# A change to a kernel

A Trainium2 kernel in raw Bass. Each change is traced through the code before it is run; then its result is given, and at the end why.

## The inputs

From the reference program:

~~~python
D_MODEL = 1024
BATCH = 1
SEQ = 512
DEPTH = 1
MIX_WIDTH = D_MODEL
MOBA_WIDTH = MIX_WIDTH // 2
MOBA_HEAD_DIM = 64
MOBA_HEADS = MOBA_WIDTH // MOBA_HEAD_DIM
MOBA_BLOCK = 256
MOBA_TOPK = 3
QUERY_CHUNK = 128
GDN_WIDTH = MIX_WIDTH - MOBA_WIDTH
GDN_HEAD_DIM = 128
GDN_HEADS = GDN_WIDTH // GDN_HEAD_DIM
GDN_CONV = 4
GDN_CHUNK = 64
IN_SPLITS = (MOBA_WIDTH,) * 4 + (GDN_WIDTH,) * 4 + (GDN_HEADS, GDN_HEADS)
IN_WIDTH = sum(IN_SPLITS)
RMS_EPS = 1e-6
NEG_INF = -1e30
A_HEADS = 4
A_DK = 128
A_DV = 128
A_CHUNK = 64
A_QK_W = A_HEADS * A_DK
A_V_W = A_HEADS * A_DV
B_HEADS = 8
B_KV_GROUPS = 2
B_HPG = B_HEADS // B_KV_GROUPS
B_HEAD_DIM = 64
B_Q_W = B_HEADS * B_HEAD_DIM
B_KV_W = B_KV_GROUPS * B_HEAD_DIM
CMP_LEN = 32
CMP_STRIDE = 16
CMP_HIDDEN = 256
SEL_LEN = 64
SEL_TOPK = 16
WINDOW = 512
Q_BLOCK = 128
FORCE_SCORE = 1e4
NEG = -1e30
ROPE_THETA = 500000.0
ROT_DIM = B_HEAD_DIM // 4
D_FF = 4 * D_MODEL
EPS = 1e-6
N_IN = int(sum(IN_SIZES))
def setup_inputs(seed=0):
    out = dict(first_inputs(seed))
    for name, value in second_inputs(seed + 1).items():
        if name != "x":
            out[name + "_2"] = value
    return out
def setup_inputs(seed=0):
    import zlib
    import numpy as np
    out = dict(_drawn_inputs(seed))
    spreads = {}
    factors = {'norm1_g_2': 5.4,
     'lb_param_2': 2.814,
     'hgrn_norm_g_2': 8.0,
     'cmp_pe_k_2': 8.0,
     'cmp_pe_v_2': 38.128,
     'cmp_w1_k_2': 2.87,
     'cmp_w2_k_2': 2.875,
     'norm2_g_2': 14.184,
     'final_g_2': 7.791}
    for name, (base, spread) in spreads.items():
        noise = np.random.default_rng([zlib.crc32(name.encode()), seed]).standard_normal(out[name].shape)
        drawn = base * np.exp(spread * noise) if base else spread * noise
        out[name] = __import__('jax').numpy.asarray(drawn.astype(out[name].dtype))
    for name, factor in factors.items():
        out[name] = (out[name] * factor).astype(out[name].dtype)
    return out
~~~

## The kernel

This version passes the check below. Parts that the changes do not touch are left out, as marked.

~~~python
from contextlib import ExitStack
import numpy as np
import concourse.bass as bass
from concourse import mybir
F32 = mybir.dt.float32
F32R = mybir.dt.float32r
I32 = mybir.dt.int32
ALU = mybir.AluOpType
ACT = mybir.ActivationFunctionType
AX = mybir.AxisListType.X
P = 128
T = 512
NT = T // P
D = 1024
KD = D // P
# ... lines 16 to 18 left out
H1, DH = 8, 64
HG, DG = 4, 128
N_CMP, CMP_C = 31, 32
# ... lines 22 to 64 left out
    at, out = 0, {}
# ... lines 66 to 82 left out
    row, col = np.arange(P)[:, None], np.arange(P)[None, :]
# ... lines 84 to 116 left out
def two_blocks(nc, units, consts, params, x, w_ba, norm_post, final_g, positions, pe_kv, w1_kv, w2_kv, out):
# ... lines 118 to 120 left out
    def sb(name, shape, dtype, at):
        return nc.alloc_sbuf_tensor_at(name, shape, dtype, offset=base + int(at * KB))
    with ctx:
# ... lines 124 to 128 left out
        SMALL = sb("small", [P, 384], F32, 14.5)
# ... lines 130 to 141 left out
        ident = const("ident")
# ... lines 143 to 162 left out
        for of_half, at in ((g_first, 0), (g_second, 1)):
# ... lines 164 to 175 left out
        aux = [nc.alloc_psum_tensor(f"aux{b}", [P, NC], F32) for b in range(4)]
# ... lines 177 to 190 left out
        flip_lo = sem("flip_lo")
# ... lines 192 to 210 left out
        def split_product(pe, bank, first_operand, second_operand, start, stop):
            (ah, al), (bh, bl) = first_operand, second_operand
            nc.tensor.matmul(bank, ah, bh, start=start, stop=False)
            nc.tensor.matmul(bank, ah, bl, start=False, stop=False)
            return nc.tensor.matmul(bank, al, bh, start=False, stop=stop)
        def weight_piece(pe, unit, j, b, k0, hi, lo, slab, first, last, tokens_out, halves=(0, 1)):
# ... lines 217 to 221 left out
            for kk in halves:
                k = k0 + kk
                cols = slice(b * P, (b + 1) * P)
# ... lines 225 to 246 left out
            def fill(n):
                end = min(at[0] + int(2 * n), 8 * units)
                while at[0] < end:
                    p, half = divmod(at[0], 2)
                    j, b = divmod(p, 4)
                    halves = (0, 1) if half == 0 and at[0] + 2 <= end else (half,)
                    weight_piece(pe, unit + j, j, b, 2 * j, hi, lo, slab, j == 0, j == units - 1, tokens_out, halves)
                    at[0] += len(halves)
# ... lines 255 to 260 left out
        def flip_chunk(pe, source, k, n):
            if n >= 4:
                pe.wait_ge(flip_lo, n - 3)
                pe.wait_ge(flip_hi, n - 3)
            for t in range(NT):
                done = nc.tensor.transpose(aux[k % 4][:, t * P:(t + 1) * P], source(t, k), ident)
            done.then_inc(flipped, 1)
        def flip_on_tensor(pe, source, chunks, count):
            for k in range(chunks):
                flip_chunk(pe, source, k, count + k)
        def residual_chunk(t, k):
            return X[:, t, k * P:(k + 1) * P]
        def weight_unit(pe, unit, j, hi, lo, slab, tokens_out, count):
            pe.wait_ge(flip_lo, count + 2 * j + 2)
            for b in range(4):
                weight_piece(pe, unit + j, j, b, 2 * j, hi, lo, slab, j == 0, j == UPS - 1, tokens_out)
        def opening_slab(pe, unit, slab, tokens_out, count, chunk_ready, rows):
# ... lines 278 to 280 left out
            pe.wait_ge(flip_lo, count + 2)
# ... lines 282 to 288 left out
            pe.wait_ge(flip_lo, count + KD)
            pe.wait_ge(consts_in, 16)
            pe.wait_ge(diag_ready, rows + 1)
            nc.tensor.matmul(aux[0][:], const("ones"), diag[:], start=True, stop=True).then_inc(row_summed, 1)
            weight_unit(pe, unit, 3, ht_hi, ht_lo, slab, tokens_out, count)
        def flip_hi_part(act, hi, chunks, count, weight, first=0):
            for k in range(first, chunks):
                act.wait_ge(flipped, count + k + 1)
                nc.scalar.activation(hi[:, k], aux[k % 4][:], ACT.Copy, scale=weight(k)).then_inc(flip_hi, 1)
        def flip_lo_chunk(eng, hi, lo, k, count, weight):
            eng.wait_ge(flip_hi, count + k + 1)
            nc.vector.scalar_tensor_tensor(out=lo[:, k], in0=aux[k % 4][:], scalar=weight(k),
                                           in1=hi[:, k].bitcast(F32), op0=ALU.mult,
                                           op1=ALU.subtract).then_inc(flip_lo, 1)
# ... lines 303 to 307 left out
        FLIP_A, FLIP_B = FLIP2 + KD, FLIP2 + KD + 4
# ... lines 309 to 318 left out
        def rstd_diagonal(step):
            for t in range(NT):
                done = nc.vector.tensor_scalar(diag[:, t * P:(t + 1) * P], ident, rstd[:, t:t + 1], None, ALU.mult)
# ... lines 322 to 324 left out
        def rstd_row(eng, rows):
            eng.wait_ge(row_summed, rows + 1)
            nc.vector.tensor_copy(R[:], aux[0][:]).then_inc(row_ready, 1)
            eng.wait_ge(row_ready, rows + 1)
        def small(a, n):
            return SMALL[:, a:a + n]
        ff_scale = small(348, 4)
        ss, rstd, tmp4 = small(0, 4), small(4, 4), small(8, 4)
        beta, gcol, ba, rkq, ssq = small(16, 16), small(32, 16), small(48, 32), small(80, 32), small(112, 32)
        eg, egl, dl, c_bk = small(144, 16), small(160, 16), small(176, 16), small(192, 16)
        c_kbg, c_kdec, c_rq = small(208, 16), small(224, 16), small(240, 16)
        half_ss, eps_col, deviation = small(340, 8), small(365, 1), small(366, 4)
        go_ss, go_rs, t32, nega = small(272, 16), small(288, 16), small(304, 32), small(336, 4)
        nmin, psum_, rs8 = small(0, 16), small(48, 16), small(80, 16)
# ... lines 339 to 353 left out
        def attention_on_tensor(pe, first, steps, B, score, values, fill):
            def scores(n):
# ... lines 356 to 363 left out
                score(n, B.scores[n % B.ring][:, :w], slice(t * P, (t + 1) * P), w).then_inc(scored, 1)
            def flip(n):
# ... lines 366 to 368 left out
                for j in range(n % NT + 1):
                    done = nc.tensor.transpose(B.flips[n % len(B.flips)][:, j * P:(j + 1) * P],
                                               B.pr[:, n % B.ring, j * P:(j + 1) * P], ident)
                done.then_inc(probs_flipped, 1)
            def weigh(n):
# ... lines 374 to 377 left out
                for j in range(t + 1):
                    done = nc.tensor.matmul(B.values[n % len(B.values)][:, :DH],
# ... lines 380 to 391 left out
        def attention_on_scalar(act, first, steps, B, beside):
            def move(n):
                w = (n % NT + 1) * P
                act.wait_ge(probs_flipped, first + n + 1)
                nc.scalar.activation(B.pt[:, n % 2, :w], B.flips[n % len(B.flips)][:, :w],
                                     ACT.Copy).then_inc(probs_out, 1)
            for n in range(steps + B.lag):
                if n < steps:
# ... lines 400 to 403 left out
                    nc.scalar.activation(B.pr[:, n % B.ring, :w], B.pr[:, n % B.ring, :w], ACT.Exp,
                                         scale=-1.0, bias=nmin[:, m:m + 1],
# ... lines 406 to 409 left out
        def attention_on_vector(eng, first, steps, B, step, stage, parts, opened, bias, gate, result, beside):
# ... lines 411 to 416 left out
            def negate(n):
# ... lines 418 to 422 left out
                nc.vector.tensor_tensor_reduce(
                    out=B.pr[:, n % B.ring, :w], in0=B.scores[n % B.ring][:, :w], in1=bias(n)[:, T - w:],
                    scale=1.0, scalar=3.0e38, op0=ALU.add, op1=ALU.min,
                    accum_out=nmin[:, m:m + 1]).then_inc(biased, 1)
            def finish(n):
# ... lines 428 to 435 left out
                nc.vector.scalar_tensor_tensor(out=result(n), in0=B.values[n % len(B.values)][:, :DH],
# ... lines 437 to 456 left out
        on = {n: sem(n) for n in names}
        def as_heads(bank):
            return bank[:].rearrange("p (h t) -> p h t", h=HG)
        def as_blocks(bank, rows=slice(0, P)):
            return bank[rows, 0:HG * DH].rearrange("p (h t) -> p h t", h=HG)
# ... lines 462 to 470 left out
        PB2 = sb("feature_major_2", [P, 16, T], F32, 96)
        PA2 = sb("token_major_2", [P, 3, NT, NC], F32, 128)
        VH, AG, VSW = PA2[:, 0], PA2[:, 1], PA2[:, 2]
# ... lines 474 to 481 left out
        pos = sb("positions_sb", [P, T], I32, 202)
        ks2 = sb("k_split_2", [P, 2, 2, T], F32R, 160)
        kt2 = sb("k_turned_2", [P, 2, 2, T], F32R, 136)
        kc2 = sb("cmp_tokens", [P, 2, 2, T], F32, 198)
        xc = sb("cmp_blocks", [P, 2, 2, 8, 2, CMP_C], F32, 176)
        w1 = sb("cmp_w1", [P, 2, 8, 256], F32, 96)
# ... lines 488 to 493 stand in the diff
        vcz = sb("cmp_values", [P, 2, 4, DH], F32, 134)
        lc = sb("cmp_logits", [P, NT, 8, CMP_C], F32, 184)
        pc = sb("cmp_probs", [P, NT, 8, CMP_C], F32, 188)
        pct = sb("cmp_probs_t", [P, NT, 2, P], F32, 192)
        q_st2 = [sb("q_split_even", [P, 2, T], F32R, 168), sb("q_split_odd", [P, 2, T], F32R, 128)]
        pr2 = sb("probs_2", [P, 2, T], F32, 172)
        pt2 = sb("probs_t_2", [P, 2, T], F32, 176)
        branch_banks = Banks([aux[0], aux[1]], [aux[2]], [aux[3]], pr2, pt2)
        gate_a = sb("gate_tanh_a", [P, 8, T], F32, 96)
# ... lines 503 to 511 left out
        last_y = [small(352 + t, 1) for t in range(NT)]
        c1, c2, h_ss, h_rs = small(16, 4), small(20, 4), small(32, 16), small(48, 16)
        neg_c1, decs = small(28, 4), (small(24, 4), small(12, 4))
        mn16, sm16 = small(64, 16), small(80, 16)
        names2 = ("x2_squares lb_in lb_tanh lb_done h_am gate_th h_th h_lf h_b h_exps h_tail h_et "
                 "h_kl h_ktflip h_ktm h_attn h_kv h_states h_o h_oa h_summed rot_ready rot_used roped "
                 "cmp_moved cmp_blocks hid_out hid4_ready cmp_kv cmp_z c_scores c_shift c_exp c_probs "
                 "c_flip k_split_2 c_flip_out c_values c_out sine m_merged mt_hi_s mt_lo_s x3_squares "
                 "square_s ffhi_s fflo_s x4_squares final_s final_n last_scale trig_in gate_tanh v_scaled g_silu ya_ready hid_zero ").split()
        for n in names2:
            on[n] = sem(n)
        pos_in, fin_in, pe_in, w2_in = sem("pos_in"), sem("fin_in"), sem("pe_in"), sem("w2_in")
        keys_turned = sem("keys_turned")
        w1_in = [sem(f"w1_in{j}") for j in range(2)]
        w1_used = sem("w1_used")
        CHUNKS = HG_CHUNK
        def chunked(buf):
# ... lines 529 to 535 stand in the diff
            nc.tensor.matmul(bank[:], const("rope_swap"), PB2[:, ch], start=True, stop=True)\
                .then_inc(on["rot_ready"], 1)
        def hgrn_head_on_tensor(pe, h, fill):
            KD, KT, QL, KL = (HB[f"{n}{h % 2}"] for n in ("KD", "KT", "QL", "KL"))
            fill(4)
            if h == 3:
                pe.wait_ge(on["rot_used"], 4)
# ... lines 543 to 545 left out
            for t in range(NT):
                done = nc.tensor.transpose(aux[0][:, t * P:(t + 1) * P], KL[:, t * P:(t + 1) * P], ident)
# ... lines 548 to 550 left out
            for t in range(NT):
                a, m, z = t * P, t * P + CHUNKS, (t + 1) * P
                qd = PB2[:, h]
# ... lines 554 to 581 left out
        def pe_second(pe):
            pe.wait_ge(flip_hi, FLIP2 - 2)
            pe.wait_ge(flip_lo, FLIP2 - 2)
            for t in range(NT):
                pe.wait_ge(on["post_done"], t + 1)
                for k in range(2):
                    done = nc.tensor.transpose(aux[k][:, t * P:(t + 1) * P], residual_chunk(t, k), ident)
# ... lines 589 to 591 left out
            pe.wait_ge(flip_lo, FLIP2 + 2)
# ... lines 593 to 600 left out
            pe.wait_ge(flip_lo, FLIP2 + 4)
# ... lines 602 to 605 left out
            pe.wait_ge(flip_lo, FLIP2 + 6)
            fill(4)
            pe.wait_ge(flip_lo, FLIP2 + 8)
# ... lines 609 to 612 left out
            weight_slab(pe, U_B2 + UPS, ht_hi, ht_lo, SLAB_B2 + 1, False)
            weight_slab(pe, U_AI, ht_hi, ht_lo, SLAB_AI, True)
            for b in range(4):
                pe.wait_ge(acc_out[b], SLAB_Q2)
            for h in range(HG):
                hgrn_head_on_tensor(pe, h, slab_in_pieces(pe, h * UPS + U_Q2, ht_hi, ht_lo, h + SLAB_Q2, h >= 2))
            fill = slab_in_pieces(pe, U_GATE, ht_hi, ht_lo, SLAB_GATE, False)
# ... lines 620 to 671 stand in the diff
                                                   pc[:, 2 * a + t, 4 * g:4 * g + 4], ident)
                done.then_inc(on["c_flip"], 1)
            for t in range(NT):
                pe.wait_ge(on["c_flip_out"], t // 2 + 1)
                if t >= 2:
                    pe.wait_ge(on["c_out"], t - 1)
                for g in range(2):
                    done = nc.tensor.matmul(aux[t % 2][:, g * 256:(g + 1) * 256], pct[:, t, g], vcz[:, g],
# ... lines 680 to 683 left out
            def branch_fill(n):
                for p in range(pieces_by(n - 1), pieces_by(n)):
                    if p < 48:
                        gates[p // 16](1)
                    else:
                        halves[(p - 48) // 8](1)
            def branch_values(n, j):
                a = n // STEPS * P + n // NT % 2 * DH
                return VSW[:, j, a:a + DH]
            def branch_score(n, bank, tokens, w):
                branch, group = n // STEPS, n // NT % 2
                q = q_st2[n // 8 % 2][:, group, tokens]
                nc.tensor.matmul(bank, q, ks2[:, branch, group, :w], start=True, stop=False)
                return nc.tensor.matmul(bank, q, kt2[:, branch, group, :w], start=False, stop=True)
# ... lines 698 to 700 left out
            flip_on_tensor(pe, lambda t, k: YB[:, t, k * P:(k + 1) * P], 4, FLIP_B)
            with pe.Fori(0, 2) as s:
                weight_slab(pe, s * 2 + (U_BR + 4), yb_hi, yb_lo, s + (SLAB_BR + 2), False, units=2,
                            operand=(flip_lo, FLIP_B))
# ... lines 705 to 738 left out
        def hgrn_exps_on_scalar(act, h):
# ... lines 740 to 745 left out
            nc.scalar.activation(HB[f"KD{h % 2}"][:], HB["B"][:], ACT.Exp, scale=-1.0).then_inc(on["h_exps"], 1)
# ... lines 747 to 749 left out
        def hgrn_head_on_scalar(act, h):
            act.wait_ge(on["h_ktflip"], h + 1)
            nc.scalar.activation(HB["KTM"][:], aux[0][:], ACT.Copy).then_inc(on["h_ktm"], 1)
            act.wait_ge(on["h_o"], h + 1)
            nc.scalar.activation(OA[:, :, h], aux[3][:].rearrange("p (t d) -> p t d", t=NT),
                                 ACT.Copy).then_inc(on["h_oa"], 1)
# ... lines 756 to 758 left out
        def act_second(act):
# ... lines 760 to 771 left out
            nc.scalar.activation(deviation, ss, ACT.Sqrt, scale=1.0 / D,
                                 bias=eps_col).then_inc(on["x2_squares"], 1)
            act.wait_ge(on["lb_in"], 1)
            nc.scalar.activation(c1, c1, ACT.Tanh, scale=0.5).then_inc(on["lb_tanh"], 1)
            for b in range(4):
                act.wait_ge(acc_out[b], SLAB_AI)
            nc.scalar.activation(PB2[:, 4:8], PB2[:, 4:8], ACT.Tanh, scale=0.5).then_inc(on["h_th"], 1)
            act.wait_ge(on["h_th"], 1)
            act.wait_ge(on["lb_done"], 1)
            for h in range(HG):
                nc.scalar.activation(LF[:, h], PB2[:, 4 + h], ACT.Ln, scale=c1[:, h:h + 1],
# ... lines 783 to 785 left out
            for b in range(4):
                wait_bank(act, b, SLAB_AI, U_AI + UPS - 1)
                nc.scalar.activation(VH[:, b], acc[b][:], ACT.Copy, scale=rstd[:, b:b + 1]).then_inc(acc_out[b], 1)
            act.wait_ge(on["trig_in"], 1)
            nc.scalar.activation(rope[:], rope[:], ACT.Sin).then_inc(on["sine"], 1)
            def move_tokens(kv, ch):
                for g in range(2):
                    src = PB2[g * DH:(g + 1) * DH, ch]
                    act.dma_start(kc2[0:DH, kv, g], src).then_inc(on["cmp_moved"], 16)
                    act.dma_start(kc2[DH:P, kv, g, 0:T - 1], src[:, 1:T]).then_inc(on["cmp_moved"], 16)
            for h in range(HG):
# ... lines 797 to 799 left out
                for b in range(4):
                    wait_bank(act, b, h + SLAB_Q2, h * UPS + (U_Q2 + UPS - 1))
                    if h >= 2:
                        nc.scalar.activation(PA2[:, h - 1, b], acc[b][:], ACT.Copy,
                                             scale=rstd[:, b:b + 1]).then_inc(acc_out[b], 1)
                    else:
                        nc.scalar.activation(PB2[:, h * 4 + (8 + b)], acc[b][:], ACT.Copy).then_inc(acc_out[b], 1)
# ... lines 807 to 810 left out
                    move_tokens(1, 15)
            for b in range(4):
                act.wait_ge(acc_out[b], SLAB_GATE)
            for ab in range(2):
                act.dma_start(w1[:, ab].rearrange("p a b -> p (a b)"), w1_kv[0, ab]).then_inc(w1_in[ab], 16)
            act.dma_start(pe[:].rearrange("p a b -> p (a b)"), pe_kv).then_inc(pe_in, 16)
            act.dma_start(w2[:].rearrange("p a b c -> p (a b c)"), w2_kv).then_inc(w2_in, 16)
# ... lines 818 to 823 stand in the diff
                        act.wait_ge(w1_used, ab + 1)
# ... lines 825 to 836 stand in the diff
                    flip_hi_part(act, ya_hi, 4, FLIP_A, lambda k: param("hgrn_norm"))
                    act.wait_ge(on["k_split_2"], 2)
                    act.dma_start(kt2[0:DH].bitcast(F32), ks2[DH:P].bitcast(F32)).then_inc(keys_turned, 16)
                    act.dma_start(kt2[DH:P].bitcast(F32), ks2[0:DH].bitcast(F32)).then_inc(keys_turned, 16)
            for a in range(2):
                half = slice(2 * a, 2 * a + 2)
                act.wait_ge(on["c_shift"], a + 1)
                nc.scalar.activation(pc[:, half], lc[:, half], ACT.Exp).then_inc(on["c_exp"], 1)
            for a in range(2):
                half = slice(2 * a, 2 * a + 2)
                act.wait_ge(on["c_flip"], a + 1)
                nc.scalar.activation(pct[:, half].rearrange("p t g q -> p (t g q)"), aux[2 + a][:],
                                     ACT.Copy).then_inc(on["c_flip_out"], 1)
            for t in range(NT):
                act.wait_ge(on["c_values"], t + 1)
                nc.scalar.activation(YB[:, t], aux[t % 2][:], ACT.Copy).then_inc(on["c_out"], 1)
            def gates_tanh(n, gate, at):
                for b in range(4):
                    act.wait_ge(acc_out[b], SLAB_GATE + n + 1)
                nc.scalar.activation(gate[:, at:at + 4], gate[:, at:at + 4], ACT.Tanh,
                                     scale=0.5).then_inc(on["gate_tanh"], 1)
            gates_tanh(0, gate_a, 0)
            def gates_beside(n):
                slab = pieces_by(n - 5) // 16
                if slab in (1, 2, 3) and pieces_by(n - 6) < 16 * slab:
                    gates_tanh(slab, *((gate_a, 4), (gate_b, 0), (gate_b, 4))[slab - 1])
            attention_on_scalar(act, SELECTED, 2 * STEPS, branch_banks, gates_beside)
            flip_hi_part(act, yb_hi, 4, FLIP_B, lambda k: 1.0)
            with act.Fori(0, 2) as s:
                for b in range(4):
                    act.wait_ge(on["m_merged"], s * 4 + (b + 1))
                    nc.scalar.activation(mt_hi[:, s * 4 + b], gate_b[:, s * 4 + b], ACT.Copy, scale=0.5)\
# ... lines 869 to 874 left out
            with act.Fori(0, FF_HALVES) as f:
                with act.Fori(0, FF1_SLABS) as i:
# ... lines 877 to 880 left out
                    for b in range(4):
                        act.wait_ge(on["square_s"], f * 16 + i * 4 + (b + 1))
                        nc.scalar.activation(ff_hi[:, i * 4 + b], ff_s[:, b], ACT.Copy).then_inc(on["ffhi_s"], 1)
            act.dma_start(fin_w[:], final_g).then_inc(fin_in, 16)
            nc.scalar.activation(small(364, 1), rstd[:, 0:1], ACT.Sqrt, scale=0.0)
# ... lines 886 to 890 left out
            def first_half_scaled(t):
                act.wait_ge(on["last_scale"], t + 1)
                nc.scalar.activation(xn[:, t, 0:NC], xn[:, t, 0:NC], ACT.Copy,
                                     scale=last_y[t]).then_inc(on["final_s"], 1)
            for t in range(NT):
                squares_of_half(0, t)
            for t in range(NT):
                squares_of_half(1, t)
                nc.scalar.activation(deviation[:, t:t + 1], half_ss[:, 4 + t:5 + t], ACT.Sqrt, scale=1.0 / D,
# ... lines 900 to 904 left out
        def dve_second(eng, step):
            V = nc.vector
            def mean_root(squares):
                eng.wait_ge(squares, NT)
                step(V.tensor_scalar(ss, ss, 1.0 / D, EPS, ALU.mult, ALU.add))
                rsqrt(step, ss, rstd, tmp4)
# ... lines 911 to 933 left out
            step(V.reciprocal(rstd, deviation))
            rstd_diagonal(step)
            rstd_row(eng, 1)
            def feature_slab_out(i):
                for b in range(4):
                    wait_bank(eng, b, i + SLAB_B2, i * UPS + (U_B2 + UPS - 1))
                    V.tensor_tensor(PB2[:, i * 4 + b], acc[b][:], R[:], ALU.mult).then_inc(acc_out[b], 1)
# ... lines 941 to 955 left out
            def rotary(bank, n):
                ch, turned = ROPED[n], rope_t[:, n % 2]
                eng.wait_ge(on["rot_ready"], n + 1)
                V.tensor_tensor(turned, bank[:], rope[:, 1], ALU.mult).then_inc(on["rot_used"], 1)
                step(V.tensor_tensor(PB2[:, ch], PB2[:, ch], rope[:, 0], ALU.mult))
                eng.wait_ge(on["rot_used"], n + 2)
                V.tensor_tensor(PB2[:, ch], PB2[:, ch], turned, ALU.add).then_inc(on["roped"], 1)
                eng.wait_ge(on["roped"], n + 1)
            def hgrn_gates_on_vector(h):
                B, E, KD, KT, QL, KL = HB["B"], HB["E"], *(HB[f"{n}{h % 2}"] for n in ("KD", "KT", "QL", "KL"))
                q, k, dec = PB2[:, h], PB2[:, 4 + h], decs[h % 2]
# ... lines 967 to 988 left out
                end = slice(CHUNKS - 1, CHUNKS)
# ... lines 990 to 996 left out
            def hgrn_head_on_vector(h):
                one, dec = slice(h, h + 1), decs[h % 2]
# ... lines 999 to 1022 left out
            for h in range(HG):
# ... lines 1024 to 1030 left out
                if h == 2:
                    for b in range(4):
                        eng.wait_ge(acc_out[b], SLAB_Q2 + 2)
                    V.tensor_tensor(PB2[:, 15], PB2[:, 15], R[:], ALU.mult).then_inc(on["v_scaled"], 1)
# ... lines 1035 to 1037 left out
            rotary(aux[0], N_ROPED - 1)
            V.memset(hid[:], 0.0).then_inc(on["hid_zero"], 1)
            step(V.memset(kcz[:], 0.0))
# ... lines 1041 to 1043 left out
            halves_of = (slice(0, DH), slice(DH, P))
            for g in range(2):
                step(V.tensor_copy(ks2[halves_of[g], :, g], PB2[halves_of[g], 13:15]))
            for g in range(2):
                V.tensor_tensor(ks2[halves_of[1 - g], :, g], PB2[halves_of[g], 13:15],
# ... lines 1049 to 1052 left out
            for kv in range(2):
                tokens = kc2[:, kv].rearrange("p g (c l two) -> p l (g c) two", l=8, two=2)[:, :, :, 0]
                for ab in range(2):
                    done = V.tensor_tensor(
                        xc[:, kv, ab].rearrange("p l g c -> p l (g c)"), tokens,
                        pe[:, kv, 8 * ab:8 * ab + 8].unsqueeze(2).to_broadcast([P, 8, 2 * CMP_C]), ALU.add)
                    if ab == 0:
                        step(done)
                done.then_inc(on["cmp_blocks"], 1)
            eng.wait_ge(on["g_silu"], 1)
            for t in range(NT):
                step(V.tensor_tensor(OA[:, t], OA[:, t], spread(h_rs[:, t * HG:(t + 1) * HG], DG), ALU.mult))
                step(V.tensor_tensor(AG[:, t], AG[:, t], OA[:, t].rearrange("p h d -> p (h d)"), ALU.mult))
            V.memset(vcz[:], 0.0).then_inc(on["ya_ready"], 1)
            eng.wait_ge(on["ya_ready"], 1)
            flip_lo_part(eng, ya_hi, ya_lo, 4, FLIP_A, lambda k: param("hgrn_norm"))
# ... lines 1069 to 1097 stand in the diff
            def per_row(column):
                return column.rearrange("p (t h) -> p t h", t=2)
            def each_column(column):
                return per_row(column).unsqueeze(3).to_broadcast([P, 2, 8, CMP_C])
            for a in range(2):
                half = slice(2 * a, 2 * a + 2)
                eng.wait_ge(on["c_scores"], a + 1)
                for t in range(2):
                    step(V.scalar_tensor_tensor(
                        out=lc[:, 2 * a + t], in0=aux[a][:].rearrange("p (t h c) -> p t h c", t=2, h=8)[:, t],
                        scalar=-DH ** -0.5, in1=tables_of("cmp_hide", a)[:, t], op0=ALU.mult, op1=ALU.add))
# ... lines 1109 to 1111 left out
            for a in range(2):
                half = slice(2 * a, 2 * a + 2)
                eng.wait_ge(on["c_exp"], a + 1)
                step(V.tensor_tensor(pc[:, half], pc[:, half], tables_of("cmp_keep", a), ALU.mult))
                step(V.tensor_reduce(per_row(sm16), pc[:, half], AX, ALU.add))
                step(V.tensor_scalar(sm16, sm16, 1e-30, None, ALU.max))
                step(V.reciprocal(sm16, sm16))
# ... lines 1119 to 1124 stand in the diff
                if part < 2:
                    return V.tensor_scalar(both[own, g], q[own], -DH ** -0.5, None, ALU.mult)
                return V.scalar_tensor_tensor(out=both[other, g], in0=q[own], scalar=-DH ** -0.5,
                                              in1=both[own, g].bitcast(F32), op0=ALU.mult, op1=ALU.subtract)
            for part in range(3):
                step(branch_stage(0, part))
            branch_stage(0, 3).then_inc(q_staged, 1)
            eng.wait_ge(on["c_out"], NT)
            def branch_a_out(s, b):
                if s == 0 and b == 0:
                    eng.wait_ge(on["gate_tanh"], 2)
                chunk = gate_a[:, s * 4 + b]
# ... lines 1137 to 1139 left out
            def banks_beside(n):
                for p in range(pieces_by(n - 3), pieces_by(n - 2)):
                    slab, at = divmod(p, 16)
                    half, part = divmod(p - 48, 8)
                    if slab < 3 and at >= 12:
                        scale_gate(slab + 1, at - 12, *((gate_a, 4), (gate_b, 0), (gate_b, 4))[slab])
# ... lines 1146 to 1149 left out
            def branch_gate(n):
                a = branch_head(n) * 3 + 1 + n // STEPS
                return sg[:, n % NT, a:a + 1]
            def branch_result(n):
                a = branch_head(n) * DH
                return YB[:, n % NT, a:a + DH]
# ... lines 1156 to 1165 left out
            with eng.Fori(0, 2) as s:
                for b in range(4):
# ... lines 1168 to 1172 left out
                    V.tensor_tensor(both, gate_a[:, s * 4 + b], TM[:, b % 2], ALU.add).then_inc(on["m_merged"], 1)
# ... lines 1174 to 1176 left out
            def add_to_residual(slab, last_unit, n, scale=None):
                for b in range(4):
                    wait_bank(eng, b, slab, last_unit)
                    cols = X[:, b, n * NC:(n + 1) * NC] if isinstance(n, int) else X[:, b, bass.ts(n, NC)]
                    if scale is None:
                        V.tensor_tensor(cols, cols, acc[b][:], ALU.add).then_inc(acc_out[b], 1)
                    else:
                        V.scalar_tensor_tensor(out=cols, in0=acc[b][:], scalar=scale[:, b:b + 1], in1=cols,
# ... lines 1185 to 1190 left out
            step(V.tensor_tensor(ff_scale, rstd, rstd, ALU.mult))
# ... lines 1192 to 1209 left out
            new = slice(NC, D)
# ... lines 1211 to 1227 left out
        def sp_rest(sp):
            rows = out.rearrange("(t p) d -> p t d", p=P)
            for t in range(NT):
# ... lines 1231 to 1235 left out
                sp.dma_start(rows[:, t], xn[:, t]).then_inc(stored, 16)
# ... lines 1237 to 1239 left out
        def _(sp):
            rows = x.rearrange("(t p) d -> p t d", p=P)
            def columns_in(q):
                cols = slice(q * 2 * P, (q + 1) * 2 * P)
                sp.dma_start(X[:, :, cols], rows[:, :, cols]).then_inc(x_in[q], 16)
# ... lines 1245 to 1266 left out
            for pair in range(4):
                sp.wait_ge(on["k_split_1"], pair + 1)
                turned = others_turned if pair else first_turned
                sp.dma_start(kt1[0:DH, pair].bitcast(F32), ks1[DH:P, pair].bitcast(F32)).then_inc(turned, 16)
                sp.dma_start(kt1[DH:P, pair].bitcast(F32), ks1[0:DH, pair].bitcast(F32)).then_inc(turned, 16)
# ... lines 1272 to 1274 left out
        def _(pool):
            def split(unit, i, j, reused, pieces):
# ... lines 1277 to 1285 left out
                else:
                    for kk in range(2):
                        for first in (0, NC // 2):
                            cols = slice(first, first + NC // 2)
# ... lines 1290 to 1320 left out
        def delta_tile_on_tensor(pe, n, fill):
            def per_head(bank, left, right, start=True, stop=True):
                for h in range(HG):
                    done = nc.tensor.matmul(bank[:, h * P:(h + 1) * P], left(h), right(h), start=start, stop=stop)
# ... lines 1325 to 1335 left out
            def per_block(bank, left, right):
                for h in range(HG):
                    for rows in blocks:
                        done = nc.tensor.matmul(bank[rows, h * DH:(h + 1) * DH], left[rows, h], right[rows, h],
# ... lines 1340 to 1342 left out
            for h in range(HG):
                for rows in blocks:
                    done = nc.tensor.matmul(aux[0][rows, h * DH:(h + 1) * DH], G["UB"][rows, h], ident[rows, rows],
# ... lines 1346 to 1362 left out
            for h in range(HG):
                done = nc.tensor.matmul(aux[1][lower, h * DH:(h + 1) * DH], G["CROSS"][upper, h], G["TB"][upper, h],
# ... lines 1365 to 1369 left out
            for h in range(HG):
                done = nc.tensor.matmul(aux[3][upper, h * DH:(h + 1) * DH], G["XS"][lower, h], G["U"][lower, h, DH:P],
# ... lines 1372 to 1393 left out
        def _(pe):
# ... lines 1395 to 1403 left out
            def flip_convolved(first, last):
                for n in range(first, last):
# ... lines 1406 to 1408 left out
                    for t in range(NT):
                        done = nc.tensor.transpose(aux[n % 2][:, t * P:(t + 1) * P],
                                                   PB[:, n, t * P:(t + 1) * P], ident)
# ... lines 1412 to 1457 left out
        def delta_tile_on_scalar(act, n, beside_root):
# ... lines 1459 to 1464 left out
            nc.scalar.activation(G["TB"][:], as_blocks(aux[0]), ACT.Copy).then_inc(on["t0_out"], 1)
            for m in range(6):
                rows = slice(0, P) if m < 5 else blocks[1]
                act.wait_ge(on["x_ready"], n * 6 + m + 1)
                nc.scalar.activation(G["XS"][rows], as_blocks(aux[1], rows), ACT.Copy).then_inc(on["x_out"], 1)
            act.wait_ge(on["wt_ready"], n + 1)
            nc.scalar.activation(G["WN"][:], aux[0][:], ACT.Copy, scale=-1.0).then_inc(on["wn_out"], 1)
            act.wait_ge(on["vn_ready"], n + 1)
            nc.scalar.activation(G["VN"][:], aux[1][:], ACT.Copy).then_inc(on["vn_out"], 1)
        @block.scalar
        def _(act):
# ... lines 1476 to 1491 left out
            def tokens_of(n):
# ... lines 1493 to 1497 left out
                elif n < 8:
                    nc.scalar.activation(sq[:, n - 4], aux[n % 2][:], ACT.Square).then_inc(on["g_square"], 1)
                    nc.scalar.activation(KM[:, n - 4], aux[n % 2][:], ACT.Copy).then_inc(on["g_copy"], 1)
                else:
                    nc.scalar.activation(VM[:, n - 8], aux[n % 2][:], ACT.Copy).then_inc(on["g_copy"], 1)
# ... lines 1503 to 1513 left out
            nc.scalar.activation(ba_row[0:8], aux[2][0:8, :], ACT.Copy).then_inc(on["ba_row_out"], 1)
# ... lines 1515 to 1519 left out
            nc.scalar.activation(heads(beta), bv[:, :, 0:4], ACT.Tanh, scale=0.5).then_inc(on["ba_tanh"], 1)
            nc.scalar.activation(nega, param("a_log", 0, HG), ACT.Exp).then_inc(on["ba_tanh"], 1)
            nc.scalar.activation(t32[:, 0:16], t32[:, 0:16], ACT.Exp, scale=-1.0).then_inc(on["ba_exps"], 1)
# ... lines 1523 to 1533 left out
            for b in range(4):
                wait_bank(act, b, SLAB_DZ, U_DZ + UPS - 1)
                nc.scalar.activation(DZ[:, b], acc[b][:], ACT.Copy, scale=rstd[:, b:b + 1]).then_inc(acc_out[b], 1)
# ... lines 1537 to 1540 left out
            def tile_on_scalar(n, by_token, beside_root=lambda: None):
                delta_tile_on_scalar(act, n, beside_root)
                for b in range(4):
                    wait_bank(act, b, n + SLAB_Q1, n * UPS + (U_Q1 + UPS - 1))
                    if by_token:
                        nc.scalar.activation(PA[:, n + -2, b], acc[b][:], ACT.Copy,
                                             scale=rstd[:, b:b + 1]).then_inc(acc_out[b], 1)
                    else:
                        nc.scalar.activation(PB[:, n * 4 + (12 + b)], acc[b][:], ACT.Copy).then_inc(acc_out[b], 1)
# ... lines 1550 to 1580 left out
        def _(eng):
# ... lines 1582 to 1739 left out
                    step(V.tensor_tensor(G["S"][:], G["S"][:], spread(egl[:, four], DG), ALU.mult))
                    step(V.tensor_tensor(G["S"][:], G["S"][:], as_heads(aux[3]), ALU.add))
# ... lines 1742 to 1813 left out
            for t in range(NT):
# ... lines 1815 to 1817 left out
                V.reciprocal(rstd[:, t:t + 1], deviation[:, t:t + 1]).then_inc(acc_out[t], 1)
# ... lines 1819 to 1827 left out
def kernel(**inputs):
# ... lines 1829 to 1833 left out
    kv = w2[:, 2560:3328]
    gate = w2[:, 3352:5400]
    at = lambda m, *starts: [m[:, c:c + NC] for c in starts]
# ... lines 1837 to 1863 left out
    w1 = np.stack([a["cmp_w1_k_2"][0], a["cmp_w1_v_2"][0]]).reshape(2, 2, 8, P, 256).transpose(0, 1, 3, 2, 4)
# ... lines 1865 to 1886 left out
~~~

## The check

Each version is built for the chip and then run in the instruction-level simulator with its race detector on. The run must end, and the outputs must be finite and agree with the reference within bounds. A version can fail by a data race, a semaphore race, a deadlock, NaN or inf, wrong values, a read of memory that it has not written, or a refusal by the build. The simulator fills memory that was never written with NaN and refuses most reads of bytes that still belong to an earlier tile.

## Change 1, to the kernel above

~~~diff
--- before.py
+++ after.py
@@ -488,6 +488,9 @@
         w2 = sb("cmp_w2", [P, 2, 2, P], F32, 128)
         hid4 = sb("cmp_hidden_4", [P, 2, 2, 4, CMP_C], F32, 130)
         hid = sb("cmp_hidden", [P, 2, 2, 2, CMP_C], F32, 132)
+        hraw = [sb("cmp_hidden_rows_k", [P, P], F32, 198), sb("cmp_hidden_rows_v", [P, P], F32, 204)]
+        hid_rows = [slice(hh * DH, hh * DH + 2 * CMP_C - 1) for hh in range(2)]
+        hid_bank = [aux[2], aux[1]]
         pe = sb("cmp_positions", [P, 2, 16], F32, 133)
         kcz = sb("cmp_keys", [P, 2, CMP_C], F32, 133.25)
         sg = sb("branch_gates", [P, NT, N_GATE], F32, 133.5)
@@ -529,7 +532,7 @@
             return buf[:].rearrange("p (t c s) -> p t c s", c=2, s=CHUNKS)
         ROPED = (12, 13, 14, 8, 9, 10, 11)
         N_ROPED = len(ROPED)
-        GATES_AHEAD, SPARED = 7, 9
+        GATES_AHEAD, SPARED = 9, 7
         def pieces_by(n):
             return GATES_AHEAD if n < 0 else min(GATES_AHEAD + n + 1 - (n + 1) // SPARED, 64)
         def rotate(pe, bank, ch):
@@ -620,52 +623,69 @@
             fill(1)
             pe.wait_ge(on["rot_used"], N_ROPED)
             rotate(pe, aux[0], ROPED[-1])
-            fill(10)
-            for kv in range(2):
-                pe.wait_ge(on["cmp_blocks"], kv + 1)
-                if kv:
-                    pe.wait_ge(on["rot_used"], N_ROPED + 1)
+            fill(12)
+            def hidden_products(kv):
                 for ab in range(2):
                     pe.wait_ge(w1_in[ab], 16 * (kv + 1))
-                    for hh in range(2):
-                        for lp in range(8):
-                            bank = aux[2 * (1 - kv) + hh]
-                            o = bank[:, 0:2 * CMP_C].rearrange("p (g c) -> p g c", g=2)[:, :, 0:N_CMP]
-                            done = nc.tensor.matmul(o, w1[:, ab, lp, hh * P:(hh + 1) * P],
-                                                    xc[:, kv, ab, lp, :, ab:ab + N_CMP],
+                    for lp in range(8):
+                        for hh in range(2):
+                            done = nc.tensor.matmul(hid_bank[kv][hid_rows[hh], 0:P],
+                                                    xc[:, kv, ab, lp].rearrange("p g c -> p (g c)")
+                                                    [:, ab:ab + 2 * CMP_C - 1],
+                                                    w1[:, ab, lp, hh * P:(hh + 1) * P],
                                                     start=ab == 0 and lp == 0, stop=ab == 1 and lp == 7)
                     done.then_inc(w1_used, 1)
-                if kv == 0:
-                    fill(4)
-                    pe.wait_ge(on["ya_ready"], 1)
-                    pe.wait_ge(on["hid_out"], 1)
-                    flip_on_tensor(pe, lambda t, k: AG[:, t, k * P:(k + 1) * P], 4, FLIP_A)
-                    fill(1)
-                    pe.wait_ge(flip_lo, FLIP_A + 2)
-            pe.wait_ge(flip_lo, FLIP_A + 4)
+            def hidden_flip(kv):
+                pe.wait_ge(on["hid_out"], 2 * kv + 1)
+                for hh in range(2):
+                    rows, first = hid_rows[hh], P + hh * DH
+                    done = nc.tensor.transpose(hid_bank[kv][:, first:first + 2 * CMP_C - 1], hraw[kv][rows],
+                                               ident[rows, rows])
+                done.then_inc(w1_used, 1)
+            pe.wait_ge(on["cmp_blocks"], 1)
+            hidden_products(0)
+            fill(1)
+            hidden_flip(0)
+            fill(2)
+            pe.wait_ge(on["ya_ready"], 1)
+            pe.wait_ge(on["hid_out"], 2)
+            flip_on_tensor(pe, lambda t, k: AG[:, t, k * P:(k + 1) * P], 4, FLIP_A)
+            pe.wait_ge(on["cmp_blocks"], 2)
+            pe.wait_ge(on["rot_used"], N_ROPED + 1)
+            pe.wait_ge(flip_lo, FLIP_A + 2)
+            hidden_products(1)
+            pe.wait_ge(flip_lo, FLIP_A + 3)
             pe.wait_ge(w2_in, 16)
             for hh in range(2):
                 done = nc.tensor.matmul(aux[2][:, 0:2 * CMP_C], w2[:, 0, hh], hid[:, 0, hh], start=hh == 0,
                                         stop=hh == 1)
+            done.then_inc(on["cmp_kv"], 1)
             gates = [slab_in_pieces(pe, U_GATE + UPS * n, ht_hi, ht_lo, SLAB_GATE + n, False)
                      for n in range(1, GATE_SLABS)]
-            gates[0](2)
+            gates[0](1)
+            hidden_flip(1)
+            pe.wait_ge(flip_lo, FLIP_A + 4)
+            pe.wait_ge(on["cmp_z"], 1)
+            for t in range(NT):
+                for c in range(4):
+                    if t == 2 and c == 0:
+                        pe.wait_ge(on["hid_out"], 4)
+                    o = aux[t // 2][:].rearrange("p (t g c k) -> p t c g k", t=2, g=2, c=4)[:, t % 2, c]
+                    done = nc.tensor.matmul(o, PB2[:, 8 + c, t * P:(t + 1) * P], kcz[:], start=True, stop=True)
+                if t % 2:
+                    done.then_inc(on["c_scores"], 1)
             pe.wait_ge(on["hid4_ready"], 1)
             for g in range(2):
                 for hh in range(2):
                     done = nc.tensor.matmul(aux[3][:, g * DH:(g + 1) * DH], hid4[:, hh, g], w2[:, 1, hh, 0:DH],
                                             start=hh == 0, stop=hh == 1)
             done.then_inc(on["cmp_kv"], 1)
-            pe.wait_ge(on["cmp_z"], 1)
-            for t in range(NT):
-                for c in range(4):
-                    o = aux[t // 2][:].rearrange("p (t g c k) -> p t c g k", t=2, g=2, c=4)[:, t % 2, c]
-                    done = nc.tensor.matmul(o, PB2[:, 8 + c, t * P:(t + 1) * P], kcz[:], start=True, stop=True)
-                if t % 2:
-                    done.then_inc(on["c_scores"], 1)
             gates[0](GATES_AHEAD - 2)
             for a in range(2):
                 pe.wait_ge(on["c_probs"], a + 1)
+                if a:
+                    gates[0](1)
+                    pe.wait_ge(on["cmp_z"], 2)
                 for t in range(2):
                     for g in range(2):
                         done = nc.tensor.transpose(aux[2 + a][:, (2 * t + g) * P:(2 * t + g + 1) * P],
@@ -818,6 +838,7 @@
             nc.scalar.activation(AG, AG, ACT.Silu).then_inc(on["g_silu"], 1)
             nc.scalar.activation(sg[:], VSW[:, :, 2 * P:2 * P + N_GATE], ACT.Tanh, scale=0.5)\
                 .then_inc(on["gate_th"], 1)
+            nc.scalar.activation(small(364, 1), rstd[:, 0:1], ACT.Gelu_apprx_tanh, scale=0.0)
             for kv in range(2):
                 if kv == 0:
                     for ab in range(2):
@@ -825,12 +846,17 @@
                         act.dma_start(w1[:, ab].rearrange("p a b -> p (a b)"), w1_kv[1, ab])\
                             .then_inc(w1_in[ab], 16)
                 else:
-                    act.wait_ge(w1_used, 4)
+                    act.wait_ge(w1_used, 5)
                 act.wait_ge(on["hid_zero"], 1)
                 for hh in range(2):
+                    done = nc.scalar.activation(hraw[kv][hid_rows[hh]], hid_bank[kv][hid_rows[hh], 0:P], ACT.Copy)
+                done.then_inc(on["hid_out"], 1)
+                act.wait_ge(w1_used, 3 * kv + 3)
+                for hh in range(2):
+                    first = P + hh * DH
                     done = nc.scalar.activation(
                         hid[:, kv, hh, :, 0:N_CMP],
-                        aux[2 * (1 - kv) + hh][:, 0:2 * CMP_C].rearrange("p (g c) -> p g c", g=2)[:, :, 0:N_CMP],
+                        hid_bank[kv][:, first:first + DH].rearrange("p (g c) -> p g c", g=2)[:, :, 0:N_CMP],
                         ACT.Gelu_apprx_tanh)
                 done.then_inc(on["hid_out"], 1)
                 if kv == 0:
@@ -1069,29 +1095,32 @@
             def scale_gate(n, b, gate, at):
                 wait_bank(eng, b, SLAB_GATE + n, U_GATE + UPS * n + UPS - 1)
                 V.tensor_tensor(gate[:, at + b], acc[b][:], R[:], ALU.mult).then_inc(acc_out[b], 1)
-            eng.wait_ge(w1_used, 3)
-            for b in range(2):
+            eng.wait_ge(w1_used, 4)
+            for b in range(4):
                 scale_gate(0, b, gate_a, 0)
-            eng.wait_ge(on["hid_out"], 2)
+            eng.wait_ge(on["cmp_kv"], 1)
+            for g in range(2):
+                rows = slice(g * DH, (g + 1) * DH)
+                done = V.tensor_copy(kcz[rows, g], aux[2][rows, g * CMP_C:(g + 1) * CMP_C])
+                if g == 0:
+                    step(done)
+            done.then_inc(on["cmp_z"], 1)
+            eng.wait_ge(on["gate_th"], 1)
+            step(V.tensor_scalar(sg[:], sg[:], 0.5, 0.5, ALU.mult, ALU.add))
+            eng.wait_ge(on["hid_out"], 4)
             for hh in range(2):
                 done = V.tensor_copy(hid4[:, hh], hid[:, 1, hh].unsqueeze(2).to_broadcast([P, 2, 4, CMP_C]))
                 if hh == 0:
                     step(done)
             done.then_inc(on["hid4_ready"], 1)
-            eng.wait_ge(on["gate_th"], 1)
-            step(V.tensor_scalar(sg[:], sg[:], 0.5, 0.5, ALU.mult, ALU.add))
-            eng.wait_ge(on["cmp_kv"], 1)
-            for g in range(2):
-                rows = slice(g * DH, (g + 1) * DH)
-                step(V.tensor_copy(kcz[rows, g], aux[2][rows, g * CMP_C:(g + 1) * CMP_C]))
-            for h in range(4):
-                rows = slice(h * CMP_C, (h + 1) * CMP_C)
-                done = V.tensor_copy(vcz[rows, :, h], aux[3][rows, 0:2 * DH].rearrange("p (g d) -> p g d", g=2))
-                if h < 3:
-                    step(done)
-            done.then_inc(on["cmp_z"], 1)
-            for b in range(2, 4):
-                scale_gate(0, b, gate_a, 0)
+            def values_four_times():
+                eng.wait_ge(on["cmp_kv"], 2)
+                for h in range(4):
+                    rows = slice(h * CMP_C, (h + 1) * CMP_C)
+                    done = V.tensor_copy(vcz[rows, :, h], aux[3][rows, 0:2 * DH].rearrange("p (g d) -> p g d", g=2))
+                    if h < 3:
+                        step(done)
+                done.then_inc(on["cmp_z"], 1)
             def tables_of(name, a):
                 table = const(name)[:, 2 * a * CMP_C:2 * (a + 1) * CMP_C].rearrange("p (t c) -> p t c", t=2)
                 return table.unsqueeze(2).to_broadcast([P, 2, 8, CMP_C])
@@ -1119,6 +1148,8 @@
                 step(V.tensor_tensor(per_row(sm16), per_row(sm16),
                                      sg[:, half].rearrange("p t (h b) -> p t h b", b=3)[:, :, :, 0], ALU.mult))
                 V.tensor_tensor(pc[:, half], pc[:, half], each_column(sm16), ALU.mult).then_inc(on["c_probs"], 1)
+                if a == 0:
+                    values_four_times()
             def branch_stage(pair, part):
                 g, q, both = part % 2, PB2[:, 8 + pair % 4], q_st2[pair % 2]
                 own, other = halves_of[g], halves_of[1 - g]
~~~

### Trace

1. The diff in order.
 - Allocations: adds `hraw` (two [P,P] F32, 512 B per partition, at 198 and 204 KB), `hid_rows` = 0:63 and 64:127, `hid_bank` = aux[2], aux[1].
 - Schedule: `GATES_AHEAD, SPARED` goes from 7, 9 to 9, 7.
 - PE: first-layer operands swapped, plus a transpose `hidden_flip`. Fills, `cmp_kv`, scores, values and gate pieces reordered. New `cmp_z` 2 wait.
 - ACT: a Gelu dummy into small(364), wait 5, copy into `hraw`, wait `3 * kv + 3`, Gelu from columns 128 on.
 - DVE: `w1_used` 4, all four `scale_gate(0, b)` early, `kcz` copy split from `vcz` copy.
 - DVE softmax loop: `values_four_times()` when a == 0.

2. `hraw` bytes. `kc2` is 2·2·512·4 = 8 KB, 198 to 206. `hraw[0]` lies in its kv=0 half, `hraw[1]` in its kv=1, g=1 part. Does ACT overwrite tokens DVE still reads? The first copy follows `w1_used` 2, which follows PE's wait on `cmp_blocks` 1. The second follows `w1_used` 5, after PE's `cmp_blocks` 2. Both reads are over. `pct` ends at 196 and `pos` at 204. Buffers in the omitted lines could also lie there; nothing printed places one, so no fault is drawn.

3. Product indices. The stationary operand is `xc` viewed as 64 columns, sliced `ab:ab + 63`; the moving one is 128 columns of `w1`. Row r = 32g + c. For ab=0 row 32 is g=1, c=0; for ab=1 it reads column 33, g=1, c=1. This matches the old `ab:ab+N_CMP` shift. Row 31 mixes groups, but columns 0 to 63 of `xc` are all written, so it is finite, and the Gelu reads c 0:31 only. The upper half of `kc2` lacks column 511, but `two=0` reads only even columns up to 510.

4. Do interleaved groups hh=0 and hh=1 clear each other's bits in one bank? The Trainium skill's PSUM page says a starting matmul clears bank × written quadrants. Rows 0:63 cover quadrants 0 and 1; 64:127 cover 2 and 3. Each starts at lp=0, ab=0 in its own quadrants. The sums stand.

5. Flips. Input is `hraw[kv][rows]` [63,128], identity `ident[rows, rows]` [63,63], output [128,63] at columns 128:191 and 192:255. The Gelu of hh=0 reads 128..158 and 160..190; hh=1 reads 192..222 and 224..254. All are written. F32 into PSUM is legal, and starts 0 and 64 are quadrant starts.
 The two transposes read different row halves and write the same bank and all partitions with nothing between them. The PSUM page warns that two TensorE writes from different row tiles into one bank × quadrant collide. The tensor-engine page says matmuls start and end in program order, yet they may overlap. The printed lines do not close this; whether the simulator charges two PE writes is not shown. It remains the sharpest risk.

6. `w1_used` counts: products(0) 1, 2; flip(0) 3; products(1) 4, 5; flip(1) 6. ACT waits 1 and 2 for the reloads, then 3, 5, 6: right. DVE waits 4, meaning kv=1, ab=0 is consumed. `gate_a[:, 0:4]` is 96 to 104 KB, exactly `w1[:, 0]`. `hid_out` counts: copy 1, Gelu 2, copy 3, Gelu 4; PE's waits 1, 2, 3, 4 and DVE's 4 match.

7. Banks. FLIP_A uses aux[0..3]; aux[2] is freed by `hid_out` 2. products(1) into aux[1] waits `FLIP_A + 2`, so chunk 1 is read by both engines. The key matmul into aux[2] waits +3. Values into aux[3] come after +4. Scores for t=0,1 use aux[0]; t=2 uses aux[1] after `hid_out` 4. Probabilities a=0 reuse aux[2] after `cmp_z` 1; a=1 reuses aux[3] after `cmp_z` 2. No engine meets another unordered.

8. Could the new order deadlock? Gate slab 0 needs 16 pieces: 1+12+1+2 = 16, complete before products(1). DVE passes `w1_used` 4, frees all four acc banks, so `gates[0](1)` proceeds; then `hidden_flip(1)` gets `hid_out` 3 from ACT, which needs only count 5. DVE's `cmp_kv` 1 comes before that; PE's `cmp_z` 1 follows from the `kcz` copy. DVE then waits `hid_out` 4, writes `hid4`. PE meanwhile issues scores, then values, giving `cmp_kv` 2 before it waits `c_probs`. DVE runs softmax a=0, takes `cmp_kv` 2, gives `cmp_z` 2, goes on to a=1. No cycle.

9. `vcz` is first read after PE's `cmp_z` 2 wait, and the zero columns of `kcz` come from the stepped memset. `sg` is scaled before the a=0 product. `hid` column 31 stays zero from the memset, which ACT waited for. The dummy Gelu reads a finished `rstd`, and its scratch column has a later printed writer on the same engine.

10. Gate pieces: 1 + 7 + 1 = 9 = `GATES_AHEAD`. With x = n+1, count = 9 + x − x//7; at x=64 it is 64, as 7+64−7 was. PE piece p, when it is one of the first four of a slab, needs DVE to have handled p−4. New p=32 is reached at x=27, count 29 at x=23: four steps apart. Old p=35 was at x=32, with 32 reached at x=28: also four. The count rises by at most one a step, so four is the floor either way. ACT's slab test still fires once per crossing.

11. Weighing: addresses, counts and cross-engine bank order close. The riskiest new access is the second transpose in `hidden_flip`, whose row tile differs from the first's while sharing a bank; cross-engine users are closed by `pe.wait_ge(on["hid_out"], 2 * kv + 1)`, and PE order supports the rest only in part. The forecast is a pass, with a PSUM conflict as the main alternative.

Verdict before the run: it passes the check (chance of passing: 77 in 100).

### Result

The version failed with a data race.

~~~text
PsumBankConflict: PSUM bank conflict (core 0): PE WRITE(aux2) and the earlier PE WRITE(aux2) both use PSUM bank 6, partitions 0-31, and nothing orders them: the earlier instruction is PE instruction #2940 and engine PE is only synchronized with PE instructions through #2933. PSUM collision: two Tensor Engine matmuls from different row tiles (stationary operands at SBUF partitions 0 and 64, tiling mode 64x128) write the same PSUM bank quadrant (partitions 0-127 and 0-127) without ordering. The PE array runs different row tiles of one tiling mode concurrently; on trn2 this is NRT error 1004 (PSUM_COLLISION) at 4 or more fp32 columns per matmul and silently wrong sums at 1-2 columns.
Prior Instruction I-3962 :  PE Matmult wait:S[hid_out]>=1 out=[dt.float32@aux2_set+128:[[512, 128], [1, 63]]] in=[dt.float32@consts_sb_49_set:[[2369, 63], [1, 63]], dt.float32@cmp_hidden_rows_k_135_set:[[128, 63], [1, 128]]] start_tensor_calc=True stop_tensor_calc=True is_transpose=True tile_size=(64, 128) tile_position=(0, 0) 
Current Instruction I-3963 :  PE Matmult out=[dt.float32@aux2_set+192:[[512, 128], [1, 63]]] in=[dt.float32@consts_sb_49_set+151680:[[2369, 63], [1, 63]], dt.float32@cmp_hidden_rows_k_135_set+8192:[[128, 63], [1, 128]]] start_tensor_calc=True stop_tensor_calc=True is_transpose=True tile_size=(64, 128) tile_position=(64, 0)  update:S[w1_used]++1
~~~

## Trying a fix

Step 5 found this fault: I-3962 and I-3963 are `hidden_flip(0)`'s two transposes, at row tiles 0 and 64, columns +128 and +192 of aux2. The second needs a wait on the first's completion. `hidden_flip(1)` repeats the slip in aux[1], so the shared function is mended.

~~~diff
--- before.py
+++ after.py
@@ -640,7 +640,8 @@
                 for hh in range(2):
                     rows, first = hid_rows[hh], P + hh * DH
-                    done = nc.tensor.transpose(hid_bank[kv][:, first:first + 2 * CMP_C - 1], hraw[kv][rows],
-                                               ident[rows, rows])
-                done.then_inc(w1_used, 1)
+                    nc.tensor.transpose(hid_bank[kv][:, first:first + 2 * CMP_C - 1], hraw[kv][rows],
+                                        ident[rows, rows]).then_inc(w1_used, 1)
+                    if hh == 0:
+                        pe.wait_ge(w1_used, 4 * kv + 3)
             pe.wait_ge(on["cmp_blocks"], 1)
             hidden_products(0)
@@ -847,10 +848,10 @@
                             .then_inc(w1_in[ab], 16)
                 else:
-                    act.wait_ge(w1_used, 5)
+                    act.wait_ge(w1_used, 6)
                 act.wait_ge(on["hid_zero"], 1)
                 for hh in range(2):
                     done = nc.scalar.activation(hraw[kv][hid_rows[hh]], hid_bank[kv][hid_rows[hh], 0:P], ACT.Copy)
                 done.then_inc(on["hid_out"], 1)
-                act.wait_ge(w1_used, 3 * kv + 3)
+                act.wait_ge(w1_used, 4 * kv + 4)
                 for hh in range(2):
                     first = P + hh * DH
@@ -1096,5 +1097,5 @@
                 wait_bank(eng, b, SLAB_GATE + n, U_GATE + UPS * n + UPS - 1)
                 V.tensor_tensor(gate[:, at + b], acc[b][:], R[:], ALU.mult).then_inc(acc_out[b], 1)
-            eng.wait_ge(w1_used, 4)
+            eng.wait_ge(w1_used, 5)
             for b in range(4):
                 scale_gate(0, b, gate_a, 0)
~~~

The second transpose now starts after the first has completed. The counts become products 1, 2, flip 3, 4, products 5, 6, flip 7, 8; ACT waits 1, 2, 4, 6, 8, DVE 5, PE 3 and 7. A left-out wait on `w1_used` would break, which is unlikely. Later parts of the change never ran, so a hidden bank, address or race fault is the larger risk. A pass is likelier than not. Chance of passing: 80 in 100.

The patched version passed the check.

The run confirms that the wait on the first transpose's increment, with `w1_used` recounted, lets this build pass; the patched version was not run on a chip. This cures the fault: the two writes no longer share the bank at once. The `hidden_flip(1)` order went in with the same hunk and was not tested alone. The forecast guessed that no left-out line waits on `w1_used`; such a wait could break only at a count above 2, since the counts 1 and 2 keep their meaning.

## Why change 1 failed

The deciding rule stands in the Trainium skill's PSUM page: two TensorE writes from different row tiles of one tiling mode into one bank × quadrant collide, and software must order them. Disjoint columns do not help. Before the change no hidden transpose existed: the hidden products used all 128 partitions of their operands, so they had one row tile, and each hh had its own bank. The fault is not one of the check alone: on trn2 the page measured error 1004 at four or more fp32 columns, and each transpose here writes 63.

The trace in hindsight. Step 5 found the exact pair, cited the collision warning, and then left it at "The printed lines do not close this; whether the simulator charges two PE writes is not shown." Step 11 turned that open fault into a pass. The assumption was that PE program order might protect the pair. The PSUM page leaves the ordering of different row tiles in one bank to software, and the tensor-engine page adds that such matmuls run concurrently, starting about 4 ns apart. The two-trip loop with `rows` starting at 0 and 64, outputs on `[:, first:...]`, and no wait between them settled it before the run.

To carry over. When a change splits a transpose or matmul by input partitions into parts whose outputs share a PSUM bank and a quadrant, check whether the parts are different row tiles of one tiling mode. If they are, neither disjoint columns nor TensorE queue order protects the second write; a wait for the first to complete does, and so does a separate bank for each row tile.
